# Two-layer trunk mixing windowed attention with a gated linear recurrence

A Trainium2 kernel in Tile, and a series of changes to it. Each change is traced through the code, then its result is given.

Each of the two layers normalises `x`, turns it into the split tiles of `hT`, and projects it through weight chunks that, for the most part, pass through the two-buffer pool `wp` and the accumulators of `pj`. Attention runs over eight blocks of 128 rows: `scores` and `softmax` fill a `pr` tile, `turn` transposes it into masked `pT` tiles, and `values` merges the result into `zs` with the silu gate. Four recurrence heads follow, then the up projections, the sigmoid gates and the output projection; the residual rows go through `xd` between the layers. Nearly all large intermediates share the 38 four-KiB buffers of tag `slot`, and the `bank` tag gives five PSUM banks. Semaphores are generated from the recorded accesses to each tile, and a buffer passes on only after all accessors of its earlier tile.

## The inputs

The reference program's inputs, by name, type and shape:

~~~text
x: float32 [1, 1024, 1024]
positions: int32 [1, 1024]
norm_w: float32 [2, 1024]
w_in: float32 [2, 1024, 5376]
attn_sinks: float32 [2, 8]
hgrn_norm_w: float32 [2, 128]
w_up_attn: float32 [2, 512, 1024]
w_up_hgrn: float32 [2, 512, 1024]
w_out: float32 [2, 1024, 1024]
lb_logits: float32 [2, 512]
final_norm_w: float32 [1024]
~~~

## The kernel

This version passes the check below.

~~~python
import math
from contextlib import ExitStack
import numpy as np
import concourse.bass as bass
import concourse.tile as tile
from concourse import mybir
from concourse._compat import with_exitstack
F32 = mybir.dt.float32
F32R = mybir.dt.float32r
I32 = mybir.dt.int32
AF = mybir.ActivationFunctionType
ALU = mybir.AluOpType
AX = mybir.AxisListType
P = 128
T = 1024
D = 1024
DEPTH = 2
NB = T // P
KT = D // P
NH = 8
HD = 64
NHG = 4
EPS = 1e-6
THETA = 500000.0
HALF = 8
IN_W = 5376
OQ, OKV, OZ, OQH, OF, OI, OG, OGA, OGH = 0, 512, 768, 1280, 1792, 2304, 2816, 3328, 4352
NLOW = 5
NSLOT = 38
@with_exitstack
def trunk_kernel(ctx, tc, x, positions, norm_w, w_in, attn_sinks, hgrn_norm_w, w_up_attn,
                 w_up_hgrn, w_out, lb_logits, final_norm_w, c_ident, c_side, c_upper, c_diag, c_lev,
                 c_freq, out):
    nc = tc.nc
    V, S, G, PE = nc.vector, nc.scalar, nc.gpsimd, nc.tensor
    cp = ctx.enter_context(tc.tile_pool(name="cp", bufs=1))
    wp = ctx.enter_context(tc.tile_pool(name="wp", bufs=2))
    sp = ctx.enter_context(tc.tile_pool(name="sp", bufs=NSLOT))
    ap_ = ctx.enter_context(tc.tile_pool(name="ap", bufs=2))
    st = ctx.enter_context(tc.tile_pool(name="st", bufs=3))
    dp = ctx.enter_context(tc.tile_pool(name="dp", bufs=1, space=bass.MemoryType.DRAM))
    pj = ctx.enter_context(tc.tile_pool(name="pj", bufs=3, space=bass.MemoryType.PSUM))
    ps = ctx.enter_context(tc.tile_pool(name="ps", bufs=5, space=bass.MemoryType.PSUM))
    def slot(shape, name, dt=F32):
        return sp.tile(shape, dt, tag="slot", name=name)
    def bank(shape, name):
        return ps.tile(shape, F32, tag="bank", name=name)
    def bcast_row(row, nm):
        t = slot([P, D], nm)
        nc.sync.dma_start(t, row.rearrange("(o d) -> o d", o=1).broadcast_to([P, D]))
        return t
    junk = cp.tile([P, D], F32, name="junk")
    def load_x(b, L):
        xn = slot([P, D], f"x_{L}_{b}")
        nc.sync.dma_start(xn, (x[0] if L == 0 else xd)[b * P:(b + 1) * P])
        return xn
    def load_chunk(w, c0, nm, k=KT, wide=False):
        raw = slot([P, k, P], f"wr_{nm}") if wide else wp.tile([P, k, P], F32, tag="wraw", name=f"wr_{nm}")
        nc.sync.dma_start(raw, w[:, c0:c0 + P].rearrange("(k p) c -> p k c", p=P))
        return raw
    xns = [load_x(b, 0) for b in range(2)]
    wb = bcast_row(norm_w[0], "nw_0")
    ident = cp.tile([P, P], F32, name="ident")
    nc.sync.dma_start(ident, c_ident)
    qkv = [(OQ + j * P, HD ** -0.5) for j in range(4)]
    qkv = [(OKV, 1.0)] + qkv[:2] + [(OKV + P, 1.0)] + qkv[2:]
    raws = [load_chunk(w_in[0], qkv[j][0], f"a0_{j}", wide=j > 1) for j in range(4)]
    xns += [load_x(b, 0) for b in range(2, NB)]
    xd = dp.tile([T, D], F32, name="xd")
    def rsqrt(ssum, n, scale, nm):
        ms = st.tile([P, NB], F32, tag="ms", name=f"ms_{nm}")[:, :n]
        V.tensor_scalar(out=ms, in0=ssum, scalar1=scale, scalar2=EPS, op0=ALU.mult, op1=ALU.add)
        yi = st.tile([P, NB], I32, tag="yi", name=f"yi_{nm}")[:, :n]
        V.tensor_scalar(out=yi, in0=ms.bitcast(I32), scalar1=1, scalar2=None, op0=ALU.logical_shift_right)
        y = st.tile([P, NB], F32, tag="y", name=f"y_{nm}")[:, :n]
        V.tensor_scalar(out=y.bitcast(I32), in0=yi, scalar1=-1.0, scalar2=float(0x5F3759DF),
                        op0=ALU.mult, op1=ALU.add)
        t = st.tile([P, NB], F32, tag="yt", name=f"yt_{nm}")[:, :n]
        for _ in range(3):
            V.tensor_tensor(out=t, in0=y, in1=y, op=ALU.mult)
            V.scalar_tensor_tensor(out=t, in0=t, scalar=-0.5, in1=ms, op0=ALU.mult, op1=ALU.mult)
            V.scalar_tensor_tensor(out=y, in0=t, scalar=1.5, in1=y, op0=ALU.add, op1=ALU.mult)
        return y
    def split_w(raw, nm, shape):
        hi = wp.tile(shape, F32R, tag="whi", name=f"whi_{nm}")
        lo = wp.tile(shape, F32R, tag="wlo", name=f"wlo_{nm}")
        S.copy(hi, raw)
        V.tensor_tensor(out=lo, in0=raw, in1=hi.bitcast(F32), op=ALU.subtract)
        return hi, lo
    def chunk(w, c0, nm, k=KT):
        return split_w(load_chunk(w, c0, nm, k), nm, [P, k, P])
    def proj3(acc, terms):
        n = len(terms)
        for i, (lh, ll, rh, rl) in enumerate(terms):
            PE.matmul(acc, lhsT=ll, rhs=rh, start=i == 0, stop=False)
            PE.matmul(acc, lhsT=lh, rhs=rl, start=False, stop=False)
            PE.matmul(acc, lhsT=lh, rhs=rh, start=False, stop=i == n - 1)
    class HT:
        def __init__(self, nm):
            self.hi = [[slot([P, 2, 512], f"hh_{nm}_{a}_{j}", F32R) for j in range(KT // 2)] for a in range(2)]
            self.lo = [[slot([P, 2, 512], f"hl_{nm}_{a}_{j}", F32R) for j in range(KT // 2)] for a in range(2)]
        def half(self, a, k):
            return self.hi[a][k // 2][:, k % 2], self.lo[a][k // 2][:, k % 2]
        def block(self, b, k):
            a, o = b // 4, (b % 4) * P
            h, l = self.half(a, k)
            return h[:, o:o + P], l[:, o:o + P]
    def norm_scale(xs, wb, nm, pin=False):
        keep = tc.keep_in_program_order if pin else lambda ins: ins
        n = len(xs)
        ss = st.tile([P, NB], F32, tag="ss", name=f"ss_{nm}")[:, :n]
        for j in range(n):
            keep(S.activation(junk, xs[j], AF.Square, accum_out=ss[:, j:j + 1]))
        r = rsqrt(ss, n, 1.0 / D, nm)
        for j in range(n):
            keep(V.scalar_tensor_tensor(out=xs[j], in0=xs[j], scalar=r[:, j:j + 1], in1=wb, op0=ALU.mult,
                                        op1=ALU.mult))
            yield xs[j]
    def norm_blocks(xs, wb, hT, b0, nm):
        norm_turn(norm_scale(xs, wb, nm), hT, b0, nm)
    def norm_turn(ys, hT, b0, nm):
        for b, y in enumerate(ys, b0):
            a, o = b // 4, (b % 4) * P
            for g in range(2):
                tp = bank([P, 4, P], f"tp_{nm}_{b}_{g}")
                for j in range(4):
                    k = 4 * g + j
                    PE.transpose(tp[:, j], y[:, k * P:(k + 1) * P], ident)
                for j in range(2):
                    kp = 2 * g + j
                    hi = hT.hi[a][kp][:, :, o:o + P]
                    S.copy(hi, tp[:, 2 * j:2 * j + 2])
                    V.tensor_tensor(out=hT.lo[a][kp][:, :, o:o + P], in0=tp[:, 2 * j:2 * j + 2],
                                    in1=hi.bitcast(F32), op=ALU.subtract)
    def colsA(wh, wl, hT, nm, use, groups):
        for a, o, n in groups:
            acc = pj.tile([P, n], F32, tag="pj", name=f"pj_{nm}_{a}_{o}")
            terms = []
            for k in range(KT):
                h, l = hT.half(a, k)
                terms.append((wh[:, k], wl[:, k], h[:, o:o + n], l[:, o:o + n]))
            proj3(acc, terms)
            use(a, slice(o, o + n), slice(a * 512 + o, a * 512 + o + n), acc)
    H0, H1 = (0, 0, 512), (1, 0, 512)
    def projA(w, c0, hT, nm, use):
        wh, wl = chunk(w, c0, nm)
        colsA(wh, wl, hT, nm, use, [H0, H1])
    def split_slot(raw, nm, shape):
        hi = slot(shape, f"wh_{nm}", F32R)
        lo = slot(shape, f"wl_{nm}", F32R)
        S.copy(hi, raw)
        V.tensor_tensor(out=lo, in0=raw, in1=hi.bitcast(F32), op=ALU.subtract)
        return hi, lo
    def split_rows(w, c0, n, nm, first=0):
        g = 1024 // n
        res = {}
        for k in range(0, KT, g):
            raw = wp.tile([P, g, n], F32, tag="wraw", name=f"wr_{nm}_{k}")
            nc.sync.dma_start(raw, w[k * P:(k + g) * P, c0:c0 + n].rearrange("(k p) c -> p k c", p=P))
            hi, lo = (split_w if k < first else split_slot)(raw, f"{nm}_{k}", [P, g, n])
            for j in range(g):
                res[k + j] = (hi[:, j], lo[:, j])
        return res
    hT = HT("0")
    for L in range(DEPTH):
        wi = w_in[L]
        tr = []
        def a_chunk(j, w, groups):
            if len(tr) == j:
                tr.append(slot([P, T], f"tr_{L}_{j}"))
            def use(a, o, t, acc):
                S.activation(tr[j][:, t], acc, AF.Copy, scale=qkv[j][1])
            colsA(w[0], w[1], hT, f"a{L}_{j}", use, groups)
        if L == 0:
            hT = HT("0")
            norm_blocks(xns[0:2], wb, hT, 0, "n0_0")
            aw = [split_w(raws[j], f"a0_{j}", [P, KT, P]) for j in range(2)]
            aw += [split_slot(raws[j], f"a0_{j}", [P, KT, P]) for j in range(2, 4)]
            ys = list(norm_scale(xns[2:4], wb, "n0_2", True))
            for j in range(4):
                a_chunk(j, aw[j], [(0, 0, 256)])
            norm_turn(ys, hT, 2, "n0_2")
            ys = list(norm_scale(xns[4:6], wb, "n0_4", True))
            for j in range(4):
                a_chunk(j, aw[j], [(0, 256, 256)])
            norm_turn(ys, hT, 4, "n0_4")
            norm_blocks(xns[6:8], wb, hT, 6, "n0_6")
            for j in range(4):
                a_chunk(j, aw[j], [H1])
            done = 4
            side = cp.tile([P, 2, P], F32, name="side")
            nc.sync.dma_start(side, c_side)
            upper = cp.tile([P, P], I32, name="upper")
            nc.sync.dma_start(upper, c_upper)
            never = cp.tile([P, 1], F32, name="never")
            G.memset(never, -1e30)
            mdiag = cp.tile([P, 32], F32, name="mdiag")
            nc.sync.dma_start(mdiag, c_diag)
            mlev = cp.tile([P, NLOW, 32], I32, name="mlev")
            nc.sync.dma_start(mlev, c_lev)
            freq = cp.tile([P, HALF], F32, name="freq")
            nc.sync.dma_start(freq, c_freq)
            posi = cp.tile([P, NB], I32, name="posi")
            nc.sync.dma_start(posi, positions.rearrange("o (b p) -> p (o b)", p=P))
            sink = cp.tile([P, DEPTH, NH], F32, name="sink")
            nc.sync.dma_start(sink, attn_sinks.rearrange("(o l) h -> o l h", o=1).broadcast_to([P, DEPTH, NH]))
            hnw = cp.tile([P, DEPTH], F32, name="hnw")
            nc.sync.dma_start(hnw, hgrn_norm_w.rearrange("l p -> p l"))
            lbl = cp.tile([P, DEPTH, NHG], F32, name="lbl")
            nc.sync.dma_start(lbl, lb_logits.rearrange("l (h p) -> p l h", p=P))
            lbm = cp.tile([P, NHG], F32, name="lbm")
            tc.keep_in_program_order(V.tensor_tensor(out=lbm, in0=lbl[:, 0], in1=lbl[:, 1], op=ALU.max))
            lbe = cp.tile([P, DEPTH, NHG], F32, name="lbe")
            for l in range(DEPTH):
                V.tensor_tensor(out=lbe[:, l], in0=lbl[:, l], in1=lbm, op=ALU.subtract)
            S.activation(lbe, lbe, AF.Exp)
            lbs = cp.tile([P, NHG], F32, name="lbs")
            V.tensor_tensor(out=lbs, in0=lbe[:, 0], in1=lbe[:, 1], op=ALU.add)
            V.reciprocal(lbs, lbs)
            lsm = cp.tile([P, DEPTH, NHG], F32, name="lsm")
            for l in range(DEPTH):
                V.tensor_tensor(out=lsm[:, l], in0=lbe[:, l], in1=lbs, op=ALU.mult)
            lb = cp.tile([P, DEPTH, NHG], F32, name="lb")
            V.tensor_tensor(out=lb[:, 0], in0=lsm[:, 0], in1=lsm[:, 0], op=ALU.subtract)
            lbc = cp.tile([P, NHG], F32, name="lbc")
            V.tensor_tensor(out=lbc, in0=lsm[:, 0], in1=lsm[:, 1], op=ALU.add)
            V.tensor_tensor(out=lb[:, 1], in0=lbc, in1=lsm[:, 0], op=ALU.subtract)
            oml = cp.tile([P, DEPTH, NHG], F32, name="oml")
            V.tensor_scalar(out=oml, in0=lb, scalar1=-1.0, scalar2=1.0, op0=ALU.mult, op1=ALU.add)
            posf = cp.tile([P, NB], F32, name="posf")
            tc.keep_in_program_order(V.tensor_copy(posf, posi))
            ang = cp.tile([P, NB, HALF], F32, name="ang")
            for b in range(NB):
                V.tensor_scalar(out=ang[:, b], in0=freq, scalar1=posf[:, b:b + 1], scalar2=None, op0=ALU.mult)
            nrn = cp.tile([P, NB, HALF], F32, name="nrn")
            big = 1.5 * 2.0 ** 23
            V.tensor_scalar(out=nrn, in0=ang, scalar1=1.0 / (2.0 * math.pi), scalar2=None, op0=ALU.mult)
            V.tensor_scalar(out=nrn, in0=nrn, scalar1=big, scalar2=None, op0=ALU.add)
            V.tensor_scalar(out=nrn, in0=nrn, scalar1=-big, scalar2=None, op0=ALU.add)
            rest = 2.0 * math.pi
            for bits in (2, 8, 8, 24):
                if bits == 24:
                    c = float(np.float32(rest))
                else:
                    e = math.floor(math.log2(rest))
                    q = 2.0 ** (e - (7 if bits == 8 else 7))
                    c = math.floor(rest / q) * q
                V.scalar_tensor_tensor(out=ang, in0=nrn, scalar=-c, in1=ang, op0=ALU.mult, op1=ALU.add)
                rest -= c
            V.tensor_scalar(out=ang, in0=ang, scalar1=3.1415925, scalar2=-3.1415925, op0=ALU.min, op1=ALU.max)
            cosn = slot([P, NB, P], "cosn")
            G.memset(cosn, 1.0)
            sinn = slot([P, NB, P], "sinn")
            G.memset(sinn, 0.0)
            S.activation(sinn[:, :, HALF:2 * HALF], ang, AF.Sin)
            S.activation(nrn, ang, AF.Sin, scale=0.5)
            V.tensor_scalar(out=sinn[:, :, 0:HALF], in0=sinn[:, :, HALF:2 * HALF], scalar1=-1.0, scalar2=None,
                            op0=ALU.mult)
            V.tensor_copy(sinn[:, :, HD:HD + 2 * HALF], sinn[:, :, 0:2 * HALF])
            V.tensor_tensor(out=nrn, in0=nrn, in1=nrn, op=ALU.mult)
            for j in (0, HALF, HD, HD + HALF):
                V.tensor_scalar(out=cosn[:, :, j:j + HALF], in0=nrn, scalar1=-2.0, scalar2=1.0, op0=ALU.mult,
                                op1=ALU.add)
            cosT = cp.tile([P, T], F32, name="cosT")
            sinT = cp.tile([P, T], F32, name="sinT")
            for src, dst in ((cosn, cosT), (sinn, sinT)):
                for g in range(2):
                    tp = bank([P, 4, P], f"tt_{g}")
                    for j in range(4):
                        PE.transpose(tp[:, j], src[:, 4 * g + j], ident)
                    S.copy(dst[:, g * 512:(g + 1) * 512], tp.rearrange("p j t -> p (j t)"))
            other = [cp.tile([P, T], F32, name=f"other_{j}") for j in range(2)]
            for j in range(2):
                G.memset(other[j], 0.0)
            scT = cp.tile([P, NB, P], F32, name="scT")
            G.memset(scT, 0.0)
        else:
            aw = [chunk(wi, qkv[j][0], f"a{L}_{j}") for j in range(2)]
            for j in range(2):
                a_chunk(j, aw[j], [H0])
            norm_blocks(xnl, wb, hT, 4, f"n{L}_1")
            for j in range(2):
                a_chunk(j, aw[j], [H1])
            done = 2
        LO, HI = slice(0, HD), slice(HD, P)
        qs, ks = [], []
        others, vn = {}, slot([P, NB, P], f"vn_{L}")
        def partner(j):
            if j != 3:
                others[j] = other[(j - j // 3) % 2]
                for r in range(2):
                    for i in range(2):
                        o = r * HD + i * HALF
                        e = r * HD + (1 - i) * HALF
                        nc.sync.dma_start(others[j][o:o + HALF], tr[j][e:e + HALF])
                return
            for g in range(2):
                tp = bank([P, 4, P], f"tv_{L}_{g}")
                for i in range(4):
                    PE.transpose(tp[:, i], tr[3][:, (4 * g + i) * P:(4 * g + i + 1) * P], ident)
                S.copy(vn[:, 4 * g:4 * g + 4], tp)
        def stack(j):
            y, o = slot([P, T], f"y_{L}_{j}"), others[j]
            G.tensor_tensor(out=y, in0=tr[j], in1=cosT, op=ALU.mult)
            V.tensor_tensor(out=o, in0=o, in1=sinT, op=ALU.mult)
            V.tensor_tensor(out=y, in0=y, in1=o, op=ALU.add)
            if j == 0:
                for g, (own, far) in enumerate(((LO, HI), (HI, LO))):
                    ks.append([slot([P, T], f"ks_{L}_{g}_{r}", F32R) for r in range(2)])
                    hi, lo = ks[g][1 - g], ks[g][g]
                    S.copy(hi[own], y[own])
                    V.tensor_tensor(out=lo[own], in0=y[own], in1=hi[own].bitcast(F32), op=ALU.subtract)
                    nc.sync.dma_start(lo[far].bitcast(F32), hi[own].bitcast(F32))
                    nc.sync.dma_start(hi[far].bitcast(F32), lo[own].bitcast(F32))
            else:
                qs.append([slot([P, T], f"qs_{L}_{j}_{r}", F32R) for r in range(2)])
                ql = slot([P, T], f"ql_{L}_{j}", F32R)
                for q, own, far in ((qs[-1][0], LO, HI), (qs[-1][1], HI, LO)):
                    S.copy(q[own], y[own])
                    V.tensor_tensor(out=ql[own], in0=y[own], in1=q[own].bitcast(F32), op=ALU.subtract)
                    nc.sync.dma_start(q[far].bitcast(F32), ql[own].bitcast(F32))
        for j in ([0, 1, 3] if L == 0 else [0, 1]):
            partner(j)
        for j in range(done, 6):
            a_chunk(j, chunk(wi, qkv[j][0], f"a{L}_{j}"), [H0, H1])
            if L == 0 and j == 4:
                stack(0)
                stack(1)
                partner(2)
            elif L == 0:
                stack(2)
            elif j == 2:
                stack(0)
            elif j == 3:
                stack(1)
            elif j == 4:
                stack(2)
            else:
                stack(4)
            partner(j)
        zs = [[slot([P, 2, 512], f"z_{L}_{a}_{j}") for j in range(2)] for a in range(2)]
        zdone, adone = set(), [0, 0]
        probs = {}
        def z(j, w, a):
            def use(a, o, t, acc):
                n = adone[a] * P
                out = zs[a][j // 2][:, j % 2]
                if n:
                    S.activation(acc[:, :n], acc[:, :n], AF.Silu)
                    V.tensor_tensor(out=out[:, :n], in0=acc[:, :n], in1=out[:, :n], op=ALU.mult)
                if n < 512:
                    S.activation(out[:, n:], acc[:, n:], AF.Silu)
                zdone.add((j, a))
            colsA(w[0], w[1], hT, f"z{L}_{j}", use, [(a, 0, 512)])
        def scores(b):
            nm = f"{L}_{b}"
            f = 0 if b else 1
            mx = st.tile([P, NH], F32, tag="mx", name=f"mx_{nm}")
            pr = slot([P, NH, P], f"pr_{nm}")
            qc = slice(b * P, (b + 1) * P)
            kc = slice((b - 1 + f) * P, (b + 1) * P)
            for g in range(2):
                scs = [bank([P, 2, 2, P], f"sc_{nm}_{g}_{r}") for r in range(2)]
                for i in range(2):
                    for r in range(2):
                        PE.matmul(scs[r][:, i, f:].rearrange("p t k -> p (t k)"), lhsT=qs[2 * g + i][r][:, qc],
                                  rhs=ks[g][r][:, kc], start=True, stop=False)
                    for r, own in enumerate((LO, HI)):
                        PE.matmul(scs[r][:, i, f:].rearrange("p t k -> p (t k)"), lhsT=qs[2 * g + i][r][own, qc],
                                  rhs=ks[g][1 - r][own, kc], start=False, stop=True)
                for r in range(2):
                    pv = pr[:, 4 * g:4 * g + 4].rearrange("p (i r) k -> p i r k", r=2)[:, :, r]
                    S.copy(pv, scs[r][:, :, 1])
                    V.copy_predicated(pv, upper.unsqueeze(1).broadcast_to([P, 2, P]),
                                      scs[r][:, :, 0] if b else never.unsqueeze(2).broadcast_to([P, 2, P]))
                V.tensor_reduce(out=mx[:, 4 * g:4 * g + 4], in_=pr[:, 4 * g:4 * g + 4], axis=AX.X, op=ALU.max)
            V.tensor_tensor(out=mx, in0=mx, in1=sink[:, L], op=ALU.max)
            probs[b] = (pr, mx)
        def softmax(b):
            nm = f"{L}_{b}"
            pr, mx = probs[b]
            sm = st.tile([P, NH], F32, tag="sm", name=f"sm_{nm}")
            es = st.tile([P, NH], F32, tag="es", name=f"es_{nm}")
            V.tensor_tensor(out=es, in0=sink[:, L], in1=mx, op=ALU.subtract)
            V.tensor_scalar(out=mx, in0=mx, scalar1=-1.0, scalar2=None, op0=ALU.mult)
            S.activation(es, es, AF.Exp)
            for h in range(NH):
                S.activation(pr[:, h], pr[:, h], AF.Exp, bias=mx[:, h:h + 1], accum_out=sm[:, h:h + 1])
            V.tensor_tensor(out=sm, in0=sm, in1=es, op=ALU.add)
            V.reciprocal(sm, sm)
            V.tensor_tensor(out=pr, in0=pr, in1=sm.unsqueeze(2).broadcast_to([P, NH, P]), op=ALU.mult)
        def turn(b):
            pr, _ = probs[b]
            probs[b] = []
            for g in range(2):
                tp = bank([P, 2, 2, P], f"tp_{L}_{b}_{g}")
                for j in range(4):
                    PE.transpose(tp[:, j % 2, j // 2], pr[:, 4 * g + j], ident)
                pT = slot([P, 2, 4, P], f"pT_{L}_{b}_{g}")
                for pt in ([0, 1] if b else [1]):
                    V.tensor_tensor(out=pT[:, pt], in0=tp.rearrange("p r i q -> p (r i) q"),
                                    in1=side[:, pt].unsqueeze(1).broadcast_to([P, 4, P]), op=ALU.mult)
                probs[b].append(pT)
        def values(b):
            av = bank([P, 4, P], f"av_{L}_{b}")
            for g, pT in enumerate(probs.pop(b)):
                for pt in ([0, 1] if b else [1]):
                    for r in range(2):
                        PE.matmul(av[r * HD:(r + 1) * HD, 2 * g:2 * g + 2].rearrange("p h q -> p (h q)"),
                                  lhsT=vn[:, b if pt else b - 1, g * HD:(g + 1) * HD],
                                  rhs=pT[:, pt, 2 * r:2 * r + 2].rearrange("p h q -> p (h q)"),
                                  start=pt == 0 or b == 0, stop=pt == 1)
            a, o = b // 4, (b % 4) * P
            for j in range(2):
                z = zs[a][j][:, :, o:o + P]
                n = [(2 * j + i, a) in zdone for i in range(2)]
                if n[0] == n[1]:
                    n = [n[0]]
                for i, have in enumerate(n):
                    c = slice(i, i + 1 if len(n) > 1 else 2)
                    if have:
                        V.tensor_tensor(out=z[:, c], in0=av[:, 2 * j:2 * j + 2][:, c], in1=z[:, c], op=ALU.mult)
                    else:
                        S.copy(z[:, c], av[:, 2 * j:2 * j + 2][:, c])
            adone[a] += 1
        def before(u):
            if u > 3:
                turn(u - 4)
        def attend(u):
            if u > 3:
                values(u - 4)
            if 0 < u <= NB:
                scores(u - 1)
            if 1 < u <= NB + 1:
                softmax(u - 2)
        for u in range(NB):
            if u % 2 == 0:
                zw = chunk(wi, OZ + u // 2 * P, f"z{L}_{u // 2}")
            before(u)
            z(u // 2, zw, u % 2)
            if u == 0:
                if L == 0:
                    stack(4)
                stack(5)
            attend(u)
        before(NB)
        attend(NB)
        def split_act(src, nm):
            res = []
            for a in range(2):
                row = []
                for j in range(2):
                    hi = slot([P, 2, 512], f"{nm}h_{a}_{j}", F32R)
                    lo = slot([P, 2, 512], f"{nm}l_{a}_{j}", F32R)
                    S.copy(hi, src[a][j])
                    V.tensor_tensor(out=lo, in0=src[a][j], in1=hi.bitcast(F32), op=ALU.subtract)
                    row.append((hi, lo))
                res.append(row)
            return res
        bt = [[None] * 2 for _ in range(2)]
        for h in range(NHG):
            nm = f"{L}_{h}"
            if h == NHG - 1:
                asp = split_act(zs, f"a{L}")
            f1 = slot([P, T], f"f1_{nm}")
            R = slot([P, T], f"R_{nm}")
            Q = slot([P, T], f"Q_{nm}")
            gs = slot([P, T], f"gs_{nm}")
            def use_f(a, o, t, acc):
                S.activation(f1[:, t], acc, AF.Sigmoid)
                S.activation(R[:, t], acc, AF.Sigmoid, scale=-1.0)
            def use_q(a, o, t, acc):
                S.activation(Q[:, t], acc, AF.Silu)
            def use_g(a, o, t, acc):
                S.activation(gs[:, t], acc, AF.Silu)
            for u, (c, n, use) in enumerate(((OF, "f", use_f), (OQH, "qh", use_q))):
                w = chunk(wi, c + h * P, f"{n}{nm}")
                for a, half in enumerate((H0, H1)):
                    if h == 0 and 2 * u + a < 3:
                        before(NB + 1 + 2 * u + a)
                    colsA(w[0], w[1], hT, f"{n}{nm}", use, [half])
                    if h == 0 and 2 * u + a < 3:
                        attend(NB + 1 + 2 * u + a)
                if h and u == 0:
                    finish_head()
            if h == 0:
                wis = split_rows(wi, OI, 512, f"i{L}")
                it = [slot([P, NB, P], f"i_{L}_{j}") for j in range(NHG)]
                for b in range(NB):
                    acc = pj.tile([P, 512], F32, tag="pj", name=f"pi_{L}_{b}")
                    proj3(acc, [hT.block(b, k) + wis[k] for k in range(KT)])
                    for j in range(NHG):
                        if j % 2:
                            S.copy(it[j][:, b], acc[:, j * P:(j + 1) * P])
                        else:
                            V.tensor_copy(it[j][:, b], acc[:, j * P:(j + 1) * P])
            V.tensor_scalar(out=f1, in0=f1, scalar1=oml[:, L, h:h + 1], scalar2=lb[:, L, h:h + 1],
                            op0=ALU.mult, op1=ALU.add)
            V.tensor_scalar(out=R, in0=R, scalar1=oml[:, L, h:h + 1], scalar2=None, op0=ALU.mult)
            def low(lv):
                for c in range(NB):
                    for q in range(4):
                        o = c * P + q * 32
                        PE.matmul(lv[q * 32:(q + 1) * 32, c], lhsT=R[:, o:o + 32], rhs=Q[:, o:o + 32],
                                  start=True, stop=True)
            tab = slot([P, T], f"tab_{nm}")
            F = f1
            off = 0
            def grow(hh):
                nonlocal F, off
                n = T // (2 * hh)
                Fv = F[:, 0:2 * n].rearrange("p (n j) -> p n j", j=2)
                Qv = Q.rearrange("p (n j e) -> p n j e", j=2, e=hh)
                Rv = R.rearrange("p (n j e) -> p n j e", j=2, e=hh)
                V.tensor_tensor(out=Qv[:, :, 1], in0=Qv[:, :, 1], in1=Fv[:, :, 0:1].broadcast_to([P, n, hh]),
                                op=ALU.mult)
                V.tensor_tensor(out=Rv[:, :, 0], in0=Rv[:, :, 0], in1=Fv[:, :, 1:2].broadcast_to([P, n, hh]),
                                op=ALU.mult)
                Fn = tab[:, off:off + n]
                V.tensor_tensor(out=Fn, in0=Fv[:, :, 0], in1=Fv[:, :, 1], op=ALU.mult)
                off += n
                F = Fn
            acc = ap_.tile([P, NB, 32], F32, tag="acc", name=f"acc_{nm}", bufs=1)
            lvs = bank([P, 2, NB, 32], f"lv_{nm}_0")
            low(lvs[:, 0])
            V.tensor_tensor(out=Q, in0=Q, in1=f1, op=ALU.mult)
            V.tensor_tensor(out=acc, in0=lvs[:, 0], in1=mdiag.unsqueeze(1).broadcast_to([P, NB, 32]), op=ALU.mult)
            for lv in range(NLOW):
                j = (lv + 1) % 2
                if j == 0:
                    lvs = bank([P, 2, NB, 32], f"lv_{nm}_{lv + 1}")
                low(lvs[:, j])
                V.copy_predicated(acc, mlev[:, lv].unsqueeze(1).broadcast_to([P, NB, 32]), lvs[:, j])
                grow(1 << lv)
            for q in range(4):
                G.tensor_copy(scT[q * 32:(q + 1) * 32, :, q * 32:(q + 1) * 32], acc[q * 32:(q + 1) * 32])
            l32 = bank([P, NB, 32], f"l32_{nm}")
            for c in range(NB):
                for q in (0, 2):
                    o = c * P + q * 32
                    PE.matmul(l32[q * 32:(q + 1) * 32, c], lhsT=R[:, o:o + 32], rhs=Q[:, o + 32:o + 64],
                              start=True, stop=True)
            for q in (0, 2):
                S.copy(scT[q * 32:(q + 1) * 32, :, (q + 1) * 32:(q + 2) * 32], l32[q * 32:(q + 1) * 32])
            grow(32)
            l64 = bank([P, NB, 64], f"l64_{nm}")
            for c in range(NB):
                o = c * P
                PE.matmul(l64[0:64, c], lhsT=R[:, o:o + 64], rhs=Q[:, o + 64:o + 128], start=True, stop=True)
            S.copy(scT[0:64, :, 64:128], l64[0:64])
            grow(64)
            kn = slot([P, NB, P], f"kn_{nm}")
            for g in range(2):
                tp = bank([P, 4, P], f"tn_{nm}_{g}")
                for j in range(4):
                    PE.transpose(tp[:, j], R[:, (4 * g + j) * P:(4 * g + j + 1) * P], ident)
                S.copy(kn[:, 4 * g:4 * g + 4], tp)
            SS = slot([P, NB, P], f"S_{nm}")
            for g in range(2):
                kv = bank([P, 4, P], f"kv_{nm}_{g}")
                n = 4 if g == 0 else 3
                for j in range(n):
                    c = 4 * g + j
                    PE.matmul(kv[:, j], lhsT=kn[:, c], rhs=it[h][:, c], start=True, stop=True)
                for j in range(n):
                    c = 4 * g + j
                    if c == 0:
                        V.tensor_copy(SS[:, 1], kv[:, 0])
                    else:
                        V.scalar_tensor_tensor(out=SS[:, c + 1], in0=SS[:, c], scalar=F[:, c:c + 1],
                                               in1=kv[:, j], op0=ALU.mult, op1=ALU.add)
            ot = slot([P, NB, P], f"o_{nm}")
            so = st.tile([P, NB], F32, tag="so", name=f"so_{nm}")
            pos_ = []
            for g in range(2):
                po = bank([P, 4, P], f"po_{nm}_{g}")
                for j in range(4):
                    c = 4 * g + j
                    PE.matmul(po[:, j], lhsT=scT[:, c], rhs=it[h][:, c], start=True, stop=c == 0)
                    if c:
                        PE.matmul(po[:, j], lhsT=Q[:, c * P:(c + 1) * P], rhs=SS[:, c], start=False, stop=True)
                S.copy(ot[:, 4 * g:4 * g + 4], po)
                sq = tab[:, 0:512].rearrange("p (j v) -> p j v", j=4)
                S.activation(sq, ot[:, 4 * g:4 * g + 4], AF.Square)
                V.tensor_reduce(out=so[:, 4 * g:4 * g + 4], in_=sq, axis=AX.X, op=ALU.add)
            ro = rsqrt(so, NB, 1.0 / P, f"o{nm}")
            V.tensor_tensor(out=ot, in0=ot, in1=ro.unsqueeze(2).broadcast_to([P, NB, P]), op=ALU.mult)
            projA(wi, OG + h * P, hT, f"g{nm}", use_g)
            def finish_head(h=h, nm=nm, ot=ot, gs=gs):
                for a in range(2):
                    if h % 2 == 0:
                        bt[a][h // 2] = slot([P, 2, 512], f"b_{L}_{a}_{h // 2}")
                    tp = bank([P, 4, P], f"tb_{nm}_{a}")
                    for j in range(4):
                        PE.transpose(tp[:, j], ot[:, 4 * a + j], ident)
                    V.scalar_tensor_tensor(out=bt[a][h // 2][:, h % 2], in0=tp.rearrange("p j q -> p (j q)"),
                                           scalar=hnw[:, L:L + 1], in1=gs[:, a * 512:(a + 1) * 512],
                                           op0=ALU.mult, op1=ALU.mult)
        def up_chunk(w, m, nm):
            raw = wp.tile([P, 4, 2 * P], F32, tag="wraw", name=f"wr_{nm}")
            nc.sync.dma_start(raw, w[:, m * P:(m + 2) * P].rearrange("(k p) c -> p k c", p=P))
            return split_w(raw, nm, [P, 4, 2 * P])
        def up(a, j, w, src, dst, nm):
            acc = pj.tile([P, 512], F32, tag="pj", name=f"pu_{nm}")
            c = slice(j * P, (j + 1) * P)
            proj3(acc, [(w[0][:, k, c], w[1][:, k, c], src[a][k // 2][0][:, k % 2], src[a][k // 2][1][:, k % 2])
                        for k in range(4)])
            S.copy(dst, acc)
        u1 = [slot([P, T], f"u1_{L}_{m}") for m in range(KT)]
        for m in range(0, KT, 2):
            w = up_chunk(w_up_attn[L], m, f"ua{L}_{m}")
            for j in range(2):
                for a in range(2):
                    up(a, j, w, asp, u1[m + j][:, a * 512:(a + 1) * 512], f"ua{L}_{m + j}_{a}")
            if m == 0:
                finish_head()
        bsp = split_act(bt, f"b{L}")
        u2 = [[slot([P, 2, 512], f"u2_{L}_{a}_{j}") for j in range(4)] for a in range(2)]
        for a in range(2):
            for m in range(0, KT, 2):
                w = up_chunk(w_up_hgrn[L], m, f"uh{L}_{a}_{m}")
                for j in range(2):
                    up(a, j, w, bsp, u2[a][m // 2][:, j], f"uh{L}_{a}_{m + j}")
        mg = [[None] * KT for _ in range(2)]
        for m in range(KT):
            def use_a(a, o, t, acc, m=m):
                S.activation(acc, acc, AF.Sigmoid)
                V.tensor_tensor(out=u1[m][:, t], in0=acc, in1=u1[m][:, t], op=ALU.mult)
            def use_h(a, o, t, acc, m=m):
                u = u2[a][m // 2][:, m % 2]
                S.activation(acc, acc, AF.Sigmoid)
                V.tensor_tensor(out=u, in0=acc, in1=u, op=ALU.mult)
                V.tensor_tensor(out=u, in0=u, in1=u1[m][:, t], op=ALU.add)
                g = slot([P, 2, 512], f"mg_{L}_{m}_{a}", F32R)
                S.copy(g[:, 0], u)
                V.tensor_tensor(out=g[:, 1], in0=u, in1=g[:, 0].bitcast(F32), op=ALU.subtract)
                mg[a][m] = g
            projA(wi, OGA + m * P, hT, f"ga{L}_{m}", use_a)
            projA(wi, OGH + m * P, hT, f"gh{L}_{m}", use_h)
        last = L == DEPTH - 1
        def load_wo(n, nm):
            return split_rows(w_out[L], n * 512, 512, f"o{L}_{n}_{nm}", 0 if n else 4)
        if last:
            wo = [load_wo(0, "l")]
            xns = [load_x(b, L) for b in range(4)]
            wo.append(load_wo(1, "l"))
            wb = bcast_row(final_norm_w, "fnw")
            def part(b, n, acc, ks):
                a, o = b // 4, (b % 4) * P
                for k in ks:
                    lh, ll = mg[a][k][:, 0, o:o + P], mg[a][k][:, 1, o:o + P]
                    PE.matmul(acc, lhsT=ll, rhs=wo[n][k][0], start=k == 0, stop=False)
                    PE.matmul(acc, lhsT=lh, rhs=wo[n][k][1], start=False, stop=False)
                    PE.matmul(acc, lhsT=lh, rhs=wo[n][k][0], start=False, stop=k == KT - 1)
            sums = {}
            def add(b, n, acc):
                xn = xns[b][:, n * 512:(n + 1) * 512]
                V.tensor_tensor(out=xn, in0=acc, in1=xn, op=ALU.add)
                if n == 0:
                    sums[b] = st.tile([P, 2], F32, tag="fs", name=f"fs_{b}", bufs=5)
                S.activation(junk[:, n * 512:(n + 1) * 512], xn, AF.Square, accum_out=sums[b][:, n:n + 1])
            def finish(b):
                V.tensor_tensor(out=sums[b][:, 0:1], in0=sums[b][:, 0:1], in1=sums[b][:, 1:2], op=ALU.add)
                r = rsqrt(sums[b][:, 0:1], 1, 1.0 / D, f"fin_{b}")
                for n in range(2):
                    c = slice(n * 512, (n + 1) * 512)
                    V.scalar_tensor_tensor(out=xns[b][:, c], in0=xns[b][:, c], scalar=r, in1=wb[:, c],
                                           op0=ALU.mult, op1=ALU.mult)
                    nc.sync.dma_start(out[0, b * P:(b + 1) * P, c], xns[b][:, c])
            accs = [pj.tile([P, 512], F32, tag="pj", name=f"po_{L}_{j}_0") for j in range(3)]
            accs.append(bank([P, 512], f"po_{L}_3_0"))
            for k in range(0, KT, 2):
                for b in range(4):
                    part(b, 0, accs[b], (k, k + 1))
            for b in range(4):
                add(b, 0, accs[b])
            for b in range(NB):
                if b > 3:
                    xns.append(load_x(b, L))
                for n in ([1] if b < 4 else [0, 1]):
                    acc = pj.tile([P, 512], F32, tag="pj", name=f"po_{L}_{b}_{n}")
                    part(b, n, acc, range(KT))
                    add(b, n, acc)
                finish(b)
        else:
            wb = bcast_row(norm_w[L + 1], f"nw_{L + 1}")
            hT = HT(f"{L + 1}")
            for a in range(2):
                xns = [load_x(4 * a + j, L) for j in range(4)]
                for n in range(2):
                    accs = [pj.tile([P, 512], F32, tag="pj", name=f"po_{L}_{a}_{n}_{j}") for j in range(3)]
                    accs.append(bank([P, 512], f"po_{L}_{a}_{n}_3"))
                    for k in range(0, KT, 2):
                        nm = f"o{L}_{a}_{n}_{k}"
                        raw = wp.tile([P, 2, 512], F32, tag="wraw", name=f"wr_{nm}")
                        nc.sync.dma_start(raw, w_out[L][k * P:(k + 2) * P, n * 512:(n + 1) * 512]
                                          .rearrange("(k p) c -> p k c", p=P))
                        wh, wl = split_w(raw, nm, [P, 2, 512])
                        for j in range(4):
                            for i in range(2):
                                lh = mg[a][k + i][:, 0, j * P:(j + 1) * P]
                                ll = mg[a][k + i][:, 1, j * P:(j + 1) * P]
                                PE.matmul(accs[j], lhsT=ll, rhs=wh[:, i], start=k + i == 0, stop=False)
                                PE.matmul(accs[j], lhsT=lh, rhs=wl[:, i], start=False, stop=False)
                                PE.matmul(accs[j], lhsT=lh, rhs=wh[:, i], start=False, stop=k + i == KT - 1)
                    for j in range(4):
                        xn = xns[j][:, n * 512:(n + 1) * 512]
                        V.tensor_tensor(out=xn, in0=accs[j], in1=xn, op=ALU.add)
                    if (a, n) == (1, 0):
                        norm_blocks(xnl, wb, hT, 0, f"n{L + 1}_0")
                for j in range(4):
                    b = 4 * a + j
                    nc.sync.dma_start(xd[b * P:(b + 1) * P], xns[j])
                xnl = xns
def _constants():
    p = np.arange(P)
    past = p[:, None] > p[None, :]
    side = np.stack([past, ~past], axis=1).astype(np.float32)
    upper = (p[None, :] > p[:, None]).astype(np.int32)
    s, t = (p % 32)[:, None], np.arange(32)[None, :]
    diag = (s == t).astype(np.float32)
    lev = np.stack([(s // (2 * h) == t // (2 * h)) & (s % (2 * h) < h) & (t % (2 * h) >= h)
                    for h in (1, 2, 4, 8, 16)], axis=1).astype(np.int32)
    freq = np.power(np.float32(THETA), -np.arange(HALF, dtype=np.float32) * np.float32(2.0 / 16)).astype(np.float32)
    return {"c_ident": np.eye(P, dtype=np.float32), "c_side": side, "c_upper": upper, "c_diag": diag, "c_lev": lev,
            "c_freq": np.ascontiguousarray(np.broadcast_to(freq, (P, HALF)))}
_INS = ["x", "positions", "norm_w", "w_in", "attn_sinks", "hgrn_norm_w", "w_up_attn", "w_up_hgrn",
        "w_out", "lb_logits", "final_norm_w"]
_OUTS = [((1, T, D), "float32")]
def kernel(**inputs):
    import concourse.bacc as _bacc
    from concourse.bass_utils import run_bass_kernel_spmd as _run
    nc = _bacc.Bacc("TRN2", target_bir_lowering=False, num_devices=1)
    given = {n: inputs[n] for n in _INS}
    given.update(_constants())
    arrays, args = {}, []
    for name, a in given.items():
        a = np.ascontiguousarray(a)
        arrays[f"in_{name}_dram"] = a
        args.append(nc.dram_tensor(f"in_{name}_dram", a.shape, mybir.dt.from_np(a.dtype), kind="ExternalInput").ap())
    for i, (shape, dtype) in enumerate(_OUTS):
        dt = mybir.dt.from_np(np.dtype(dtype))
        args.append(nc.dram_tensor(f"out_{i}_dram", shape, dt, kind="ExternalOutput").ap())
    with tile.TileContext(nc) as tc:
        trunk_kernel(tc, *args)
    r = _run(nc, [arrays], core_ids=[0])
    return r.results[0]["out_0_dram"]
~~~

## The check

Each version is built for the chip and then run in the instruction-level simulator with its race detector on. The run must end, and the outputs must be finite and agree with the reference within bounds. A version can fail by a data race (a PSUM bank conflict among them), a semaphore race, a deadlock, NaN or inf, wrong values, a read of memory that it has not written, or a refusal by the build. The simulator fills memory that was never written with NaN and refuses most reads of bytes that still belong to an earlier tile. Tile gives a tile its slot at its first write; tiles of one tag take their slots in the order in which the code first writes them, while other ready work may be reordered; a deadlock over slots is found when the kernel is built.

## Change 1, to the kernel above

~~~diff
--- before.py
+++ after.py
@@ -389,21 +389,18 @@
             V.tensor_tensor(out=sm, in0=sm, in1=es, op=ALU.add)
             V.reciprocal(sm, sm)
             V.tensor_tensor(out=pr, in0=pr, in1=sm.unsqueeze(2).broadcast_to([P, NH, P]), op=ALU.mult)
-        def turn(b):
-            pr, _ = probs[b]
-            probs[b] = []
+        def values(b):
+            nm = f"{L}_{b}"
+            pr, _ = probs.pop(b)
+            av = bank([P, 4, P], f"av_{nm}")
             for g in range(2):
-                tp = bank([P, 2, 2, P], f"tp_{L}_{b}_{g}")
+                tp = bank([P, 2, 2, P], f"tp_{nm}_{g}")
                 for j in range(4):
                     PE.transpose(tp[:, j % 2, j // 2], pr[:, 4 * g + j], ident)
-                pT = slot([P, 2, 4, P], f"pT_{L}_{b}_{g}")
+                pT = slot([P, 2, 4, P], f"pT_{nm}_{g}")
                 for pt in ([0, 1] if b else [1]):
                     V.tensor_tensor(out=pT[:, pt], in0=tp.rearrange("p r i q -> p (r i) q"),
                                     in1=side[:, pt].unsqueeze(1).broadcast_to([P, 4, P]), op=ALU.mult)
-                probs[b].append(pT)
-        def values(b):
-            av = bank([P, 4, P], f"av_{L}_{b}")
-            for g, pT in enumerate(probs.pop(b)):
                 for pt in ([0, 1] if b else [1]):
                     for r in range(2):
                         PE.matmul(av[r * HD:(r + 1) * HD, 2 * g:2 * g + 2].rearrange("p h q -> p (h q)"),
@@ -423,9 +420,6 @@
                     else:
                         S.copy(z[:, c], av[:, 2 * j:2 * j + 2][:, c])
             adone[a] += 1
-        def before(u):
-            if u > 3:
-                turn(u - 4)
         def attend(u):
             if u > 3:
                 values(u - 4)
@@ -436,14 +430,12 @@
         for u in range(NB):
             if u % 2 == 0:
                 zw = chunk(wi, OZ + u // 2 * P, f"z{L}_{u // 2}")
-            before(u)
             z(u // 2, zw, u % 2)
             if u == 0:
                 if L == 0:
                     stack(4)
                 stack(5)
             attend(u)
-        before(NB)
         attend(NB)
         def split_act(src, nm):
             res = []
@@ -476,8 +468,6 @@
             for u, (c, n, use) in enumerate(((OF, "f", use_f), (OQH, "qh", use_q))):
                 w = chunk(wi, c + h * P, f"{n}{nm}")
                 for a, half in enumerate((H0, H1)):
-                    if h == 0 and 2 * u + a < 3:
-                        before(NB + 1 + 2 * u + a)
                     colsA(w[0], w[1], hT, f"{n}{nm}", use, [half])
                     if h == 0 and 2 * u + a < 3:
                         attend(NB + 1 + 2 * u + a)
~~~

The change merges `turn` into `values`, so that each group's transposes, masked `pT` copies and value matmuls follow one another, and removes `before` with its calls. Two things are to be checked: whether the `slot` tiles `pr` and `pT` can always be released before the next first write needs their place, and whether the interleaved first writes of `tp` and `av` fit the five buffers of `bank`.

`attend` calls `values(u - 4)` before `scores(u - 1)`, so `values(b)` meets at most three `pr` tiles, b to b + 2. Beside them stand at most 33 slots: 16 of `hT`, eight of `qs`, four of `ks`, `vn` and four of `zs`. The first `pT` makes 37 of 38. The g = 1 transposes end `pr` b and the g = 0 matmuls end that `pT`, both ahead of the second `pT`, the 36th. `scores(7)` in `attend(NB)` ends the 12 `qs` and `ks` tiles, so `f1` and `R` come onto 24. Every first write finds a slot.

`av` is requested first, but the g = 0 matmuls write it first, after that group's `tp` was filled and masked. First writes therefore go `tp`, `av`, `tp`, and two of five banks are live at the last. `scores` needs two per group. By the Trainium skill's page "PSUM — Partial Sum Buffer", a starting matmul clears bits and not data; the g = 0 sums are complete when g = 1 starts on other columns.

Verdict: it passes the check.

Result: the version passed the check.

## Change 2, to the kernel above

~~~diff
--- before.py
+++ after.py
@@ -26,7 +26,7 @@
 IN_W = 5376
 OQ, OKV, OZ, OQH, OF, OI, OG, OGA, OGH = 0, 512, 768, 1280, 1792, 2304, 2816, 3328, 4352
 NLOW = 5
-NSLOT = 38
+NSLOT = 40
 @with_exitstack
 def trunk_kernel(ctx, tc, x, positions, norm_w, w_in, attn_sinks, hgrn_norm_w, w_up_attn,
                  w_up_hgrn, w_out, lb_logits, final_norm_w, c_ident, c_side, c_upper, c_diag, c_lev,
~~~

The change raises `NSLOT`, the number of buffers behind the `slot` tag of pool `sp`, from 38 to 40. Two things are to be checked: whether `sp` at 40 buffers fits in a partition of SBUF beside `cp`, `wp`, `ap_` and `st`, and whether every `load_x` from `xd` stays ordered after the store of its rows when slots come free at other times.

The Trainium skill's page "SBUF — State Buffer" leaves about 208 KiB of a partition usable after the descriptor scratch, at most 212,992 bytes. In `cp`, the tiles `junk`, `cosT`, `sinT`, two `other` and `scT` take 4,096 bytes each, 24,576 together; `side`, `mlev`, `ident` and `upper` take 2,688, and the small tiles 1,020, before any padding. `wp` holds `wraw`, `whi` and `wlo`, two buffers of 4,096 each: 24,576. That leaves at most 160,132 bytes for `sp`, the third pool opened. Its largest tile is 1,024 four-byte elements, so 40 buffers ask for 163,840, which is at least 3,708 too many. `sp` cannot be placed, and `ap_` and `st` have not been counted yet.

`xd` is itself a tile of the DRAM pool `dp`. Layer 0 stores it by `nc.sync.dma_start(xd[b * P:(b + 1) * P], xns[j])`, and layer 1 reads the same rows in `load_x`. That access pair is recorded on `xd` and ordered whatever slot `xn` gets. This place holds, but the build stops on space.

Verdict: the build refuses it.

Result: the version was refused by the build.

~~~text
ValueError: Not enough space for pool "sp" with 160 kb per partition, max_allocated=0 in MemoryType.SB. There was 156.125 kb per partition left
  Pool allocated at kernel.py:38
  line 745, in kernel: trunk_kernel(tc, *args)
~~~

## Change 3, to the kernel above

~~~diff
--- before.py
+++ after.py
@@ -26,7 +26,7 @@
 IN_W = 5376
 OQ, OKV, OZ, OQH, OF, OI, OG, OGA, OGH = 0, 512, 768, 1280, 1792, 2304, 2816, 3328, 4352
 NLOW = 5
-NSLOT = 38
+NSLOT = 39
 @with_exitstack
 def trunk_kernel(ctx, tc, x, positions, norm_w, w_in, attn_sinks, hgrn_norm_w, w_up_attn,
                  w_up_hgrn, w_out, lb_logits, final_norm_w, c_ident, c_side, c_upper, c_diag, c_lev,
~~~

The change raises `NSLOT`, the buffer count of the `slot` tag in pool `sp`, from 38 to 39. Two things are to be checked: whether every tile sharing the `slot` tag is still reused only after its last reader under the shifted rotation, and whether the bytes of 39 buffers together with those of `cp`, `wp`, `ap_` and `st` stay within one SBUF partition.

A `slot` tile takes its buffer at its first write, in code order, and gives it up only after all its recorded accessors. The `hT` tiles, for instance, stay held until `projA(wi, OGH + m * P, hT, f"gh{L}_{m}", use_h)` has read them. One buffer more shifts which address a tile gets, while each reuse still waits for the old tile's last reader. The rotation holds.

By the Trainium skill's page "SBUF — State Buffer" a partition has about 208 KiB usable, at most 212,992 bytes. `cp` sums to 28,284 before padding: six tiles of 4,096, then 2,688 for `side`, `mlev`, `ident` and `upper`, then 1,020 in small ones. `wp` takes three tags of two 4,096-byte buffers, 24,576. `sp` at 39 buffers of 4,096 takes 159,744 and still fits, with at most 388 bytes over. `ap_` is opened next. Its one tile `acc` is `[P, NB, 32]` in F32 with `bufs=1`: 256 elements, 1,024 bytes. It exceeds what remains, so `ap_` finds no room, and `st` behind it is not reached.

Verdict: the build refuses it.

Result: the version was refused by the build.

~~~text
ValueError: Not enough space for pool "ap" with 1 kb per partition, max_allocated=0 in MemoryType.SB. There was 0.125 kb per partition left
  Pool allocated at kernel.py:39
  line 745, in kernel: trunk_kernel(tc, *args)
~~~
